# A change to a kernel

A Trainium2 kernel in raw Bass. Each change is traced through the code before it is run; then its result is given, and at the end why.

## The inputs

From the reference program:

~~~python
D_MODEL = 1024
BATCH = 1
SEQ = 1024
DEPTH = 2
DEC_BATCH = 8
DEC_SEQ = 8
PAST_LEN = 512
PAGE_SIZE = 128
N_A_LAYERS = DEPTH // 2
N_B_LAYERS = DEPTH - N_A_LAYERS
D_RNN = (D_MODEL * 5) // 4
RG_BLOCKS = 16
RG_BLOCK_W = D_RNN // RG_BLOCKS
RG_CONV_W = 4
RG_C = 8.0
N_HEADS = 16
HEAD_DIM = 64
Q_BLOCK = 128
D_FF = 3 * D_MODEL
FFN_CONV_W = 3
EPS = 1e-6
kernel_name = 'yoco_rglru_fox_convffn_step'
~~~

The reference program's inputs, by name, type and shape:

~~~text
x_prompt: float32 [1, 1024, 1024]
x_sample: float32 [8, 8, 1024]
c_prompt: float32 [1, 1024]
c_sample: float32 [8, 1024]
cache_k: float32 [40, 128, 16, 64]
cache_v: float32 [40, 128, 16, 64]
cache_logf: float32 [40, 128, 16]
page_table: int32 [8, 4]
state_rglru_conv: float32 [1, 8, 3, 1280]
state_rglru_h: float32 [1, 8, 1280]
state_ffn_conv: float32 [2, 8, 2, 6144]
mod_w: float32 [2, 1024, 6144]
mod_b: float32 [2, 6144]
norm_mix_g: float32 [2, 1024]
norm_ffn_g: float32 [2, 1024]
rg_w_in: float32 [1, 1024, 2560]
rg_conv_w: float32 [1, 4, 1280]
rg_conv_b: float32 [1, 1280]
rg_wa: float32 [1, 16, 80, 80]
rg_ba: float32 [1, 1280]
rg_wx: float32 [1, 16, 80, 80]
rg_bx: float32 [1, 1280]
rg_lambda: float32 [1, 1280]
rg_w_out: float32 [1, 1280, 1024]
kv_norm_g: float32 [1024]
kv_mod_w: float32 [1024, 2048]
kv_mod_b: float32 [2048]
kv_w: float32 [1024, 2064]
kv_b_f: float32 [16]
fa_wq: float32 [1, 1024, 1024]
fa_wo: float32 [1, 1024, 1024]
ffn_w_up: float32 [2, 1024, 6144]
ffn_conv_w: float32 [2, 3, 6144]
ffn_conv_b: float32 [2, 6144]
ffn_w_down: float32 [2, 3072, 1024]
final_norm_g: float32 [1024]
~~~

## The kernel

This version passes the check below. Parts that the changes do not touch are left out, as marked.

~~~python
from contextlib import ExitStack, contextmanager
import concourse.bass as bass
from concourse import mybir
ALU = mybir.AluOpType
ACT = mybir.ActivationFunctionType
F32 = mybir.dt.float32
F32R = mybir.dt.float32r
BF16 = mybir.dt.bfloat16
AX_X = mybir.AxisListType.X
P = 128
D = 1024
KT = D // P
SEQ = 1024
NB, TD = 8, 8
TS = NB * TD
PAD = 2
S0 = SEQ + PAD
T = S0 + TS
# ... lines 19 to 27 left out
NH, HD = 16, 64
# ... lines 29 to 32 left out
LOGS = HD + 4
RING = 4
TILE_QT = ((7, 6, 1, 0), (5, 4, 3, 2))
BLOCKS = ((0, 1, 6, 7), (2, 3, 4, 5))
STEPS = (8, 6)
AHEAD = ((0, 1, 3, 5), (0, 1, 2, 4))
GROUPS = 2 * NH
# ... lines 40 to 43 left out
STEP0 = [sum(STEPS[x % 2] for x in range(g)) for g in range(GROUPS + 1)]
UNIT = KT * P
# ... lines 46 to 63 left out
class Count:
    def __init__(self, sem, n=0):
        self.sem, self.n, self.loop = sem, n, 0
    def next(self, k=1):
        self.n += k
        return self.n + self.loop
    def now(self):
        return self.n + self.loop
@contextmanager
def rounds(eng, trips, per):
    before = [(c, c.n, c.loop) for c in per]
    with eng.Fori(0, trips) as i:
        for c, k in per.items():
            c.loop = c.loop + i * k
        yield i
    for c, n, loop in before:
        assert c.n - n == per[c], (c.sem, c.n - n, per[c])
        c.n, c.loop = n + per[c] * trips, loop
def trunk(nc, I, O):
# ... lines 83 to 85 left out
    def at(name, off, shape, dt=F32):
        size = 4 if dt != BF16 else 2
        for s in shape[1:]:
            size *= s
        placed.append(off + size)
        assert off + size <= 212832, (name, off + size)
        return nc.alloc_sbuf_tensor_at(name, shape, dt, offset=B0 + off, align_bytes=4)
# ... lines 93 to 100 left out
    TB = T * 4
    O_X, O_HN, O_R3, O_W, O_C = 0, KT * TB, 3 * KT * TB, 3 * KT * TB + 65408, 3 * KT * TB + 65408 + 6 * UNIT * 4
# ... lines 103 to 159 left out
    assert placed[-1] <= O_R3 + 2 * GC * TB
# ... lines 161 to 172 left out
    XC = at("XC", O_R3, [P, RH, T])
    YG = at("YG", O_R3 + RH * TB, [P, RT, T])
    YH = at("YH", O_HN, [P, RT, T], F32R)
    YL = at("YL", O_HN + RT * TB, [P, RT, T], F32R)
    YHF = at("YHF", O_HN, [P, RT, T])
    def gate_buffers(half, j):
        if j % 2 == 0:
            return RS1[:], RI1[:], RQ1[:], RA1[:]
        return [(YHF if half else YG)[:, RH + n, :] for n in range(4)]
    f = Area(O_R3, O_W)
# ... lines 183 to 188 left out
    FST = f("FST", [P, 2 * FT, 2 * NV])
    FCW = f("FCW", [P, 2 * FT, 4])
    XS = f("XS", [P, 2, TS])
    kv = Area(O_R3, O_W)
    STG = kv("STG", [P, 2, T])
    SHI = kv("SHI", [P, 2, SEQ], F32R)
    SLO = kv("SLO", [P, 2, SEQ], F32R)
    LZ = kv("LZ", [NH, T])
    LA = kv("LA", [NH, T])
    LE = kv("LE", [NH, T])
# ... lines 199 to 221 stand in the diff
    a = Area(O_HN + KT * TB, O_R3)
    KB0 = a("KB0", [P, KT, KEYS])
    VB = a("VB", [P, NPG, D])
    b = Area(O_R3 + KT * TB, O_W)
    KB = [KB0[:], b("KB1", [P, KT, KEYS])[:]]
    w2 = Area(O_W, O_C)
    QX = w2("QX", [P, 2, KT * (P + 16)])
    SSB = w2("SSB", [P, 2, KEYS])
    SS = [SSB[:, e, :] for e in range(2)]
    VN = w2("VN", [TS, D])[:]
    CUMX = [CUMM[:], w2("CUMN", [P, KEYS])[:]]
    OS = b("OS", [P, D])
    PTS = b("PTS", [P, NPG + 1, P])
    LFP = CUMM[:, 0:PAST]
    OH = at("OH", O_R3, [P, KT, T], F32R)
# ... lines 237 to 243 stand in the diff
    names = """w_raw0 w_raw1 pool_hi split_done used_pe used_act used_dve ready0 ready1 free0 free1
        mw0 mw1 mw2 mw3 mw_used consts filled sigmoid silu mods_psum mods_row mods_turned mods_tile mods_done lam_exp sp_done x_in
# ... lines 246 to 254 stand in the diff
    def bc_t(ap):
        return ap.unsqueeze(2).broadcast_to([ap.shape[0], NB, TD])
    def req(ap):
        return ap.rearrange("p (b t) -> p b t", b=NB)
    def three(ap):
        return ap.rearrange("p (b x) -> p b x", b=3)
    def prompt(slot, rows=P):
        return three(PS[0:rows, SLOT[slot]:SLOT[slot] + 1536])[:, :, 0:PC]
    def sample(slot, rows=P):
        o = SLOT[slot] + 1024 + PC
        return PS[0:rows, o:o + TS]
    block = ctx.enter_context(nc.Block())
    @block.sync
    def _(sp):
        def weights(first, units, peel):
            k = 0
            if peel:
                for u in range(2):
                    sp.dma_start(WRAW[:, u, :], I["wstream"][u]).then_inc(S[f"w_raw{u}"], 16)
                k = 1
            with sp.Fori(k, units // 2) as i:
                for u in range(2):
                    sp.wait_ge(S["split_done"], first + i * 2 + u - 1)
                    sp.dma_start(WRAW[:, u, :], I["wstream"][i * 2 + first + u]).then_inc(S[f"w_raw{u}"], 16)
        for dst, src in ((CT, "cT"), (MODB, "mod_b"), (NGAIN, "gains"), (ID, "ident"), (CQ, "mask"),
                         (RGP, "rg_par"), (H0, "rg_h0"), (KVB, "kv_b"), (EA, "pick_head"), (BM, "req_rows"), (MQ, "pick_q")):
            sp.dma_start(dst[:], I[src]).then_inc(S["consts"], 16)
        for v in range(4):
            sp.dma_start(MW[v], I["mod_w"][v]).then_inc(S[f"mw{v}"], 16)
        sp.dma_start(X[:], I["xT"].rearrange("k p t -> p k t")).then_inc(S["x_in"], 16)
        with sp.Fori(1, MT // (2 * MB)) as i:
            for v in range(4):
                sp.wait_ge(S["mods_psum" if v % 2 else "mw_used"], i * 2 + (v // 2 - 1))
                sp.dma_start(MW[v], I["mod_w"][i * 4 + v]).then_inc(S[f"mw{v}"], 16)
        weights(0, UNITS_1, True)
        sp.wait_ge(S["lf_out"], 16)
        sp.wait_ge(S["cum_out"], 32)
        for k in range(NB):
            sp.dma_start(LFN[16 * k:16 * k + 16, :], O["lf"][:, S0 + TD * k:S0 + TD * k + TD])\
              .then_inc(S["lfn_in"], 16)
        for k in range(NB):
            for g in range(NPG):
                page = sp.value_load(I["page_table"][0:1, k * NPG + g:k * NPG + g + 1], min_val=0,
                                     max_val=I["cache_k"].shape[0] - 1)
                sp.dma_start(LFP[16 * k:16 * k + 16, g * PAGE:(g + 1) * PAGE],
                             I["cache_lf"][page]).then_inc(S["lfp_in"], 16)
        sp.wait_ge(S["const_rows"], 1)
        for n in range(2):
            sp.wait_ge(S[f"v_out{n}"], KT // 2 * 16 + 16)
            sp.wait_ge(S[f"split_out{n}"], KT * 64 + 64)
        sp.wait_ge(S["q_ready"], 2)
        sp.dma_start(MKS[:], I["mask_new"]).then_inc(S["sconst"], 16)
        def head_in(h):
            e = h % 2
            if h > 1:
                sp.wait_ge(S["s_ready"], 8 * (h - 1))
            for t, rows, src in ((Q1, 0, QSC[h, 0]), (K1, 0, KSC[h, 0]), (Q1, HD, QSC[h, 0]), (K1, HD, KSC[h, 1]),
                                 (Q2, 0, QSC[h, 1]), (K2, 0, KSC[h, 0])):
# ... lines 313 to 329 stand in the diff
        def keys(e, where, scored=None):
            for g, page in enumerate(where):
                if g == 0 and scored is not None:
                    sp.wait_ge(S["sc_psum"], scored)
                sp.dma_start(KB[e][:, :, g * PAGE:(g + 1) * PAGE], I["cache_k"][page]).then_inc(S[f"kb_in{e}"], 16)
        def values(where, weighed=None):
            for g, page in enumerate(where):
                if g == 0 and weighed is not None:
                    sp.wait_ge(S["sc_o"], weighed)
                sp.dma_start(VB[:, g, :], I["cache_v"][page]).then_inc(S["vb_in"], 16)
        first = pages(0)
        sp.wait_ge(S["weighed"], STEP0[GROUPS])
        keys(0, first)
        for e in range(2):
            sp.dma_start(KB[e][:, :, PAST:KEYS], O["kv"][0:KT, :, S0:T].rearrange("k p t -> p k t"))\
              .then_inc(S[f"new_k{e}"], 16)
        sp.dma_start(OS[:, 0:KT * TS],
# ... lines 347 to 349 left out
        with sp.Fori(0, NB // 2 - 1) as i:
# ... lines 351 to 354 left out
        sp.wait_ge(S["os_ready"], 1)
        weights(UNITS_1, UNITS_2, False)
    @block.gpsimd
    def _(pool):
# ... lines 359 to 362 left out
        raw, hi = [Count(S["w_raw0"]), Count(S["w_raw1"])], Count(S["pool_hi"])
        used = {"A": Count(S["used_act"]), "D": Count(S["used_dve"]), "P": Count(S["used_pe"])}
        def split(u, who):
# ... lines 366 to 368 left out
            pool.tensor_tensor(WH[:, u, :], WRAW[:, u, :], ZERO[:].broadcast_to([P, UNIT]),
                               ALU.add).then_inc(hi.sem, 1)
            pool.wait_ge(hi.sem, hi.next())
            pool.tensor_tensor(WL[:, u, :], WRAW[:, u, :], WH[:, u, :].bitcast(F32),
                               ALU.subtract).then_inc(S["split_done"], 1)
# ... lines 374 to 376 left out
        order = [("AA", RT), ("PD", KT), ("AA", GC), (group, NG - 1), ("DD", KT // 4), ("DD", 1), ("AA", KT),
                 ("AA", KT // 2 - 1), None, ("AA", 1), ("DD", KT // 2), ("AA", GC), (group, NG - 1),
                 ("DD", KT // 4 - 1)]
        assert 2 + sum(len(o[0]) * o[1] for o in order if o) == UNITS_1 + UNITS_2
        def output_low(p):
            pool.wait_ge(S["o_split0"], p + 1)
            pool.tensor_tensor(OL[:, p, 0:SEQ], OT[:], OH[:, p, 0:SEQ].bitcast(F32), ALU.subtract)\
                .then_inc(S["o_ready"], 1)
        def attention():
            for g in range(GROUPS):
                for a, qt in enumerate(TILE_QT[g % 2]):
                    t = 4 * g + a
                    pool.wait_ge(S["inv_done"], t + 1)
                    tile, o = weights_of(g, qt)
                    L = (qt + 1) * P
                    pool.tensor_tensor(tile[:, o:o + L], tile[:, o:o + L], RIN[:, t % 8:t % 8 + 1].broadcast_to([P, L]),
                                       ALU.mult).then_inc(S["p_normed"], 1)
# ... lines 394 to 406 left out
    def _(pe):
        split = Count(S["split_done"])
        free = [Count(S["free0"]), Count(S["free1"])]
        ready = [S["ready0"], S["ready1"]]
# ... lines 411 to 425 left out
        def unit_job(u, xh, xl, fresh=None):
            pe.wait_ge(split.sem, split.next())
            pe.wait_ge(free[u].sem, free[u].next())
# ... lines 429 to 437 left out
        def norm():
            pe.wait_ge(acc.sem, acc.next(KT))
            pe.wait_ge(free[0].sem, free[0].next())
# ... lines 441 to 473 left out
        for half in range(2):
            proj(HH, HL, RH, None if half else hn)
            for j in range(RH):
                kk = [k - RH * half for k in GATE_IN[RH * half + j]]
                pe.wait_ge(xc.sem, RH * half + max(kk) + 1)
                gw = gate_w[(RH * half + j) % 2]
                pe.wait_ge(gw.sem, gw.next(16))
                for u in range(2):
                    pe.wait_ge(free[u].sem, free[u].next())
                    for n, k in enumerate(kk):
                        for c, (lo, hi) in enumerate(PIECES):
                            mm = pe.matmul(PS[:, SLOT[u] + 512 * c:SLOT[u] + 512 * c + hi - lo], GW[:, (RH * half + j) % 2, u, n, :],
                                           XC[:, k, lo:hi], start=(n == 0), stop=(n == len(kk) - 1))
                    mm.then_inc(ready[u], 1)
        y = Count(S["y_ready"])
        def out_pair(fresh=None):
            for s in range(2):
                pe.wait_ge(free[s].sem, free[s].next())
                for u in range(2):
                    pe.wait_ge(split.sem, split.next())
# ... lines 494 to 500 left out
        with rounds(pe, KT // 2 - 1, {split: 4, free[0]: 1, free[1]: 1}):
            out_pair()
        def ffn():
            def up(pairs, fresh=None):
                proj(HH, HL, pairs, fresh)
            def down():
                chunks = act_chunk.next(GC)
                with rounds(pe, 2, {split: 2, free[0]: 2, free[1]: 2}):
                    pe.wait_ge(act_chunk.sem, chunks)
                    for u in range(2):
                        pe.wait_ge(split.sem, split.next())
                        for s in range(2):
                            pe.wait_ge(free[s].sem, free[s].next())
# ... lines 514 to 517 left out
            with rounds(pe, NG - 1, {split: 12, free[0]: 8, free[1]: 8, act_chunk: GC}):
                for u in range(2):
                    unit_job(u, HH, HL)
                down()
                up(GC - 1)
            down()
        norm()
        ffn()
        norm()
        pe.wait_ge(split.sem, split.next())
        pe.wait_ge(free[0].sem, free[0].next())
# ... lines 529 to 547 stand in the diff
            turn_values(0)
        turn_values(1)
        proj(HH, HL, KT // 2, hn)
        def scores(g, a):
            h, e, qt, t = g // 2, g // 2 % 2, TILE_QT[g % 2][a], 4 * g + a
            o, L, q = 1024 * (t % 2), (qt + 1) * P, slice(qt * P, qt * P + P)
            if g % 2 == 0 and a == 0:
                pe.wait_ge(S[f"kq_in{e}"], 128 * (h // 2 + 1))
            if t > 1:
                pe.wait_ge(S["exp_done"], t - 1)
            for lo in range(0, L, 512):
                hi = min(L, lo + 512)
                pe.matmul(PS[:, o + lo:o + hi], Q1[e][:, q], K1[e][:, lo:hi], start=True, stop=False)
                pe.matmul(PS[:, o + lo:o + hi], Q2[e][0:LOGS, q], K2[e][0:LOGS, lo:hi], start=False, stop=True)
            pe.matmul(PS[:, o + L - P:o + L], IDB[:], MSKB[:], start=False, stop=True, skip_group_check=True)\
              .then_inc(S["s_ready"], 1)
        def turn_weights(g, i):
            st, kt = STEP0[g] + i, key_tile(g, i)
            o, due = 2048 + 512 * (st % 2), 4 - first_column(g, i) // P
# ... lines 567 to 573 stand in the diff
                    mm = pe.transpose(PS[:, o + n * P:o + (n + 1) * P], tile[:, w_ + kt * P:w_ + (kt + 1) * P], ID[:])
            mm.then_inc(S["turned"], 1)
# ... lines 576 to 590 stand in the diff
        for g in range(GROUPS):
            for i in range(STEPS[g % 2]):
                turn_weights(g, i)
                if g + 1 < GROUPS and i in AHEAD[g % 2]:
                    scores(g + 1, AHEAD[g % 2].index(i))
                if i < 2 and g:
                    weigh(g - 1, STEPS[(g - 1) % 2] - 2 + i)
                if i == 3:
                    weigh(g, 0)
                    weigh(g, 1)
                if i > 3:
                    weigh(g, i - 2)
        for i in range(2):
            weigh(GROUPS - 1, STEPS[1] - 2 + i)
        pe.wait_ge(S["o_taken"], GROUPS)
        pe.wait_ge(S["vst_in"], 16)
        for k in range(KT):
            mm = pe.transpose(PS[0:TS, 2048 + k * P:2048 + (k + 1) * P], OS[:, k * TS:(k + 1) * TS], ID[:])
        mm.then_inc(S["vn_psum"], 1)
        pe.wait_ge(S["cumm_ready"], 1)
        pe.matmul(PS[:, 0:TS], EA[:], CNM[:].rearrange("p b t -> p (b t)"), start=True, stop=True)\
          .then_inc(S["cq_psum"], 1)
        pe.wait_ge(S["cq_done"], 1)
# ... lines 614 to 616 left out
        vbi, qx, scp, scpt, outs, turned_back = (Count(S[n]) for n in ("vb_in", "qx_ready", "sc_p", "sc_pt", "sc_done",
                                                                       "sc_os"))
        kbi = [Count(S["kb_in0"]), Count(S["kb_in1"])]
# ... lines 620 to 634 left out
        def turn(e, drawn=True):
# ... lines 636 to 640 left out
            pe.transpose(PS[0:TS, 2560:2560 + P], SS[e][:, PAST:KEYS], ID[:]).then_inc(S["sc_ptp"], 1)
# ... lines 642 to 678 left out
        pe.wait_ge(S["os_ready"], 1)
        pe.wait_ge(S["o_ready"], KT)
# ... lines 681 to 685 left out
    def _(act):
        ready, free = [Count(S["ready0"]), Count(S["ready1"])], [S["free0"], S["free1"]]
        sq_free, x_done, var, tn = Count(S["dve_acc"]), Count(S["x_done"]), Count(S["dve_var"]), Count(S["dve_tn"])
        me = Count(S["act_self"])
# ... lines 690 to 693 left out
        def chain(ins):
            ins.then_inc(me.sem, 1)
            act.wait_ge(me.sem, me.next())
# ... lines 697 to 735 left out
        for half in range(2):
            if half:
                act.wait_ge(S["pair_free"], 2 + RH - 1)
            with rounds(act, RH, {ready[0]: 1, ready[1]: 1, conv_free: 1}) as j:
# ... lines 740 to 744 left out
                act.activation(ru[:, :, 3:3 + TD], req(sample(0)), ACT.Copy).then_inc(free[0], 1)
                got(1)
                act.activation(three(YG[:, j + RH * half, 0:S0]), prompt(1), ACT.Gelu_apprx_tanh)
                act.activation(YG[:, j + RH * half, S0:T], sample(1), ACT.Gelu_apprx_tanh).then_inc(free[1], 1)
            for j in range(RH):
# ... lines 750 to 754 left out
                act.activation(rs[:, S0:T], sample(0), ACT.Sigmoid, bias=RGP[:, jt, 5:6]).then_inc(free[0], 1)
                act.wait_ge(ready[1].sem, ready[1].next())
                act.activation(three(ri[:, 0:S0]), prompt(1), ACT.Sigmoid, bias=RGP[:, jt, 6:7])
                act.activation(ri[:, S0:T], sample(1), ACT.Sigmoid, bias=RGP[:, jt, 6:7]).then_inc(free[1], 1)
                if jt + 2 < RT:
                    act.dma_start(GW[:, jt % 2], I["rg_gate_w"][jt + 2]).then_inc(S[f"gate_w{jt % 2}"], 16)
                act.wait_ge(free[0], ready[0].now() + 1)
                act.wait_ge(free[1], ready[1].now() + 1)
# ... lines 763 to 767 left out
                if half:
                    act.activation(YH[:, j, :], YG[:, j, :], ACT.Copy).then_inc(S["y_hi"], 1)
# ... lines 770 to 772 left out
        with act.Fori(RH, RT) as k:
            act.activation(YH[:, k, :], YG[:, k, :], ACT.Copy).then_inc(S["y_hi"], 1)
# ... lines 775 to 781 left out
        def ffn(layer):
            def chunk(n, c):
                act.wait_ge(act_rdy.sem, act_rdy.next())
                for s in range(2):
# ... lines 786 to 788 left out
                    act.activation(fu[:, :, 2:2 + TD], req(sample(s)), ACT.Copy)
                    act.activation(fu[:, :, 0:2], FHALO[:, n + FT * s, :].rearrange("p (b t) -> p b t", b=NB), ACT.Copy)
                    par = dict(scale=FCW[:, n + FT * s, 2:3], bias=FCW[:, n + FT * s, 3:4])
                    act.activation(three(FC[:, s, 0:S0]), prompt(s), ACT.Identity, **par)
                    act.activation(FC[:, s, S0:T], sample(s), ACT.Identity, **par).then_inc(free[s], 1)
# ... lines 794 to 796 left out
                act.activation(AH[:, c, :], FC[:, 0, :], ACT.Copy).then_inc(S["f_hi"], 1)
# ... lines 798 to 805 left out
            with rounds(act, GC, ones) as c:
                chunk(c, c)
            with rounds(act, NG - 1, {ready[0]: 8, ready[1]: 8, act_rdy: GC, conv: GC, prod: GC}) as g:
                chunk(g * GC + GC, 0)
                down()
                with rounds(act, GC - 1, ones) as c:
# ... lines 812 to 820 left out
        ready[0].next()
        act.wait_ge(free[0], ready[0].now() + 1)
        chain(act.activation(LA[:], LZ[:], ACT.Abs))
        chain(act.activation(LE[:], LA[:], ACT.Exp, scale=-1.0))
        act.activation(LE[:], LE[:], ACT.Ln, bias=ONES[0:NH, 0:1]).then_inc(S["lf_e"], 1)
        act.wait_ge(S["lf_ready"], 1)
        act.dma_start(O["lf"], LF[:]).then_inc(S["lf_out"], 16)
        act.wait_ge(S["lf_ready"], 4)
        act.dma_start(NCS[:, 0, :], LH[:].bitcast(F32)).then_inc(S["cum_out"], 16)
        act.dma_start(NCS[:, 1, :], LL[:].bitcast(F32)).then_inc(S["cum_out"], 16)
# ... lines 831 to 837 stand in the diff
            act.activation(STG[:, s, S0:T], sample(s), ACT.Copy).then_inc(me.sem, 1)
            act.wait_ge(me.sem, me.next())
            act.dma_start(where, STG[:, s, :]).then_inc(out[s].sem, 16)
        def halves_out(s, to, i):
            act.wait_ge(free[s], ready[s].now() + 1)
            for half in range(2):
                src = (SLO if half else SHI)
                for e in range(2):
                    act.dma_start(to[i * 4 + (2 * s + e), half], src[HD * e:HD * e + HD, s, :].bitcast(F32))\
                       .then_inc(parts[s].sem, 16)
        with rounds(act, KT // 2, {ready[0]: 1, ready[1]: 1, me: 2} | {o: 16 for o in out} | {o: 64 for o in parts}) as i:
            for s in range(2):
                got(s)
                act.wait_ge(parts[s].sem, parts[s].next(64))
                act.activation(three(SHI[:, s, :]) if SEQ % 3 == 0 else SHI[:, s, 0:2 * PC].rearrange("p (b x) -> p b x", b=2),
                               prompt(s)[:, 0:2, :], ACT.Copy)
                act.activation(SHI[:, s, 2 * PC:SEQ], prompt(s)[:, 2, 0:SEQ - 2 * PC], ACT.Copy).then_inc(S["k_hi"], 1)
                staged(s, O["kv"][i * 2 + s])
                act.sem_inc(S["k_hi"], 1)
                halves_out(s, KSC, i)
        for n in range(2):
            act.wait_ge(parts[n].sem, parts[n].now() + 64)
# ... lines 860 to 870 stand in the diff
            act.sem_inc(free[s], 1)
            act.sem_inc(S["v_staged"], 1)
# ... lines 873 to 879 stand in the diff
            value_unit(1, i * 2 + 3)
            values_split(0, i * 2 + 2)
        values_split(1, KT - 1)
        for n in range(2):
            act.wait_ge(out[n].sem, out[n].now() + 16)
            act.wait_ge(vout[n].sem, vout[n].now() + 16)
        act.wait_ge(S["lf_out"], 16)
        norm(3, sums=False)
        act.wait_ge(S["dve_lo"], 4 * KT + 1)
        with rounds(act, KT // 2, {ready[0]: 1, ready[1]: 1} | {o: 64 for o in parts}) as i:
            for s in range(2):
                got(s)
                act.wait_ge(parts[s].sem, parts[s].next(64))
                act.activation(SHI[:, s, 0:2 * PC].rearrange("p (b x) -> p b x", b=2), prompt(s)[:, 0:2, :], ACT.Copy,
                               scale=float(HD) ** -0.5)
                act.activation(SHI[:, s, 2 * PC:SEQ], prompt(s)[:, 2, 0:SEQ - 2 * PC], ACT.Copy, scale=float(HD) ** -0.5)
# ... lines 896 to 908 stand in the diff
            L = (qt + 1) * P
            act.wait_ge(S["max_done"], t + 1)
            if g > 1 and a == 0:
# ... lines 912 to 923 stand in the diff
        for a in range(4):
# ... lines 925 to 938 stand in the diff
        act.activation(VN, PS[0:TS, 2048:2048 + D], ACT.Copy).then_inc(S["vn_ready"], 1)
        nm, scp, sco = Count(S["sc_nm"]), Count(S["sc_ptp"]), Count(S["sc_o"])
        def exps(e):
            act.wait_ge(nm.sem, nm.next())
            act.activation(SS[e], SS[e], ACT.Exp, bias=NM[:, e:e + 1], accum_out=SUM[:, e:e + 1])\
               .then_inc(S["sc_exp"], 1)
        def turned():
            act.wait_ge(scp.sem, scp.next())
            act.activation(PTS[:, 0:NPG, :].rearrange("p g q -> p (g q)"), PS[:, 2048:2048 + PAST], ACT.Copy)
            act.activation(PTS[0:TS, NPG, :], PS[0:TS, 2560:2560 + P], ACT.Copy).then_inc(S["sc_pt"], 1)
        def weighed():
            act.wait_ge(sco.sem, sco.next())
            act.activation(OS[:], PS[:, 3072:4096], ACT.Copy).then_inc(S["sc_os"], 1)
        exps(0)
        with rounds(act, NB // 2 - 1, {nm: 2, scp: 2, sco: 2}):
            for e in range(2):
                turned()
                exps(1 - e)
                weighed()
        turned()
        exps(1)
        weighed()
        turned()
        weighed()
        act.wait_ge(S["sc_done"], NB)
        act.activation(OH[:, :, S0:T], OSMP[:], ACT.Copy).then_inc(S["o_hi"], 1)
        for s in range(2):
            ready[s].next(KT // 2)
        act.wait_ge(S["os_ready"], 1)
# ... lines 968 to 970 left out
        hi, yo = Count(S["act_hi"], 5 * KT), [Count(S["y_out0"]), Count(S["y_out1"])]
        for u in range(2):
            act.sem_inc(yo[u].sem, 16)
        with rounds(act, KT // 2, {tn: 2, hi: 2, yo[0]: 16, yo[1]: 16}) as i:
            for u in range(2):
                act.wait_ge(tn.sem, tn.next())
                act.wait_ge(yo[u].sem, yo[u].next(16))
                act.activation(YO[:, u, :], TN[:, u, :], ACT.Copy, scale=NGAIN[:, 5, bass.ds(i * 2 + u, 1)])\
# ... lines 979 to 984 left out
    def _(dve):
        ready, free = [Count(S["ready0"]), Count(S["ready1"])], [S["free0"], S["free1"]]
        sq, root, hi = Count(S["act_sq"]), Count(S["act_root"]), Count(S["act_hi"])
        accs, los = Count(S["dve_acc"], 2), Count(S["dve_lo"], 1)
        me = Count(S["dve_self"])
        TT, TSC, STT = dve.tensor_tensor, dve.tensor_scalar, dve.scalar_tensor_tensor
        def chain(ins):
            ins.then_inc(me.sem, 1)
            dve.wait_ge(me.sem, me.next())
        def got(s):
            dve.wait_ge(ready[s].sem, ready[s].next())
        def add_square(u):
            dve.wait_ge(sq.sem, sq.next())
            TT(ACC[:], ACC[:], SQ[:, u, :], ALU.add).then_inc(accs.sem, 1)
            dve.wait_ge(accs.sem, accs.next())
        def rms():
            got(0)
            TSC(three(ACC[:, 0:S0]), prompt(0), 1.0 / D, EPS, ALU.mult, ALU.add)
            TSC(ACC[:, S0:T], sample(0), 1.0 / D, EPS, ALU.mult, ALU.add).then_inc(S["dve_var"], 1)
            dve.wait_ge(var.sem, var.next())
            dve.sem_inc(free[0], 1)
# ... lines 1006 to 1009 left out
        def normed(n, k, u):
            if not NORMS[n]:
                TT(TN[:, u, :], X[:, k, :], RS[:], ALU.mult).then_inc(S["dve_tn"], 1)
                return
            dve.wait_ge(los.sem, los.now())
# ... lines 1015 to 1018 left out
            TT(s, s, bc_t(MOD[:, sh + k, 1:NV]), ALU.add).then_inc(S["dve_tn"], 1)
        def low(n, k, u):
            dve.wait_ge(hi.sem, hi.next())
            if NORMS[n]:
                TT(HL[:, k, :], TN[:, u, :], HH[:, k, :].bitcast(F32), ALU.subtract).then_inc(los.sem, 1)
# ... lines 1024 to 1037 left out
        def residual(s, k, gate, per_unit=1):
# ... lines 1039 to 1041 left out
            TT(req(XS[:, s, :]), req(sample(s)), bc_t(MOD[:, gate + k, 1:NV]), ALU.mult)\
              .then_inc(me.sem, 1)
            STT(three(X[:, k, 0:S0]), prompt(s), MOD[:, gate + k, 0:1], three(X[:, k, 0:S0]),
                ALU.mult, ALU.add).then_inc(free[s], 1)
            dve.wait_ge(me.sem, me.next())
            TT(X[:, k, S0:T], X[:, k, S0:T], XS[:, s, :], ALU.add).then_inc(S["x_done"], 1)
# ... lines 1048 to 1057 left out
        TT(CT[:], CT[:], SG[:], ALU.mult).then_inc(S["silu"], 1)
# ... lines 1059 to 1074 left out
        dve.sem_inc(free[0], 1)
# ... lines 1076 to 1079 left out
        rows_in, turned = Count(S["mods_psum"]), Count(S["mods_turned"])
        def rows(e):
            dve.wait_ge(rows_in.sem, rows_in.next())
            dve.tensor_copy(MROW[:, e, :], PS[0:NV, 3072 + 512 * e:3584 + 512 * e]).then_inc(S["mods_row"], 1)
        def turned_tiles(b, e):
            dve.wait_ge(turned.sem, turned.next())
# ... lines 1086 to 1118 left out
        dve.sem_inc(free[1], 1)
# ... lines 1120 to 1131 left out
        for half in range(2):
            if half:
                dve.wait_ge(ready[1].sem, ready[1].now())
            with rounds(dve, RH, {ready[0]: 1, ready[1]: 1, me: 7}) as j:
                jt = j + RH * half
                ready[0].next(), ready[1].next()
                dve.wait_ge(free[0], ready[0].now() + 1)
                ru = RU[:, 3 + S0:WU].rearrange("p (b t) -> p b t", b=NB)
                xp, xs = XC[:, j, 0:S0], req(XC[:, j, S0:T])
                TSC(xp, RU[:, 0:S0], RGP[:, jt, 0:1], RGP[:, jt, 4:5], ALU.mult, ALU.add).then_inc(me.sem, 1)
                TSC(xs, ru[:, :, 0:TD], RGP[:, jt, 0:1], RGP[:, jt, 4:5], ALU.mult, ALU.add).then_inc(me.sem, 1)
                me.next(2)
                for k in (1, 2, 3):
                    dve.wait_ge(me.sem, me.now())
                    STT(xp, RU[:, k:k + S0], RGP[:, jt, k:k + 1], xp, ALU.mult, ALU.add).then_inc(me.sem, 1)
                    STT(xs, ru[:, :, k:k + TD], RGP[:, jt, k:k + 1], xs, ALU.mult, ALU.add)\
                        .then_inc(me.sem if k < 3 else S["xc_ready"], 1)
# ... lines 1149 to 1152 left out
            for j in range(RH):
# ... lines 1154 to 1157 left out
                STT(rs, ra, 1.0, rs, ALU.add, ALU.mult).then_inc(me.sem, 1)
                TT(ri, ri, XC[:, j, :], ALU.mult).then_inc(me.sem, 1)
                dve.wait_ge(me.sem, me.next(2))
# ... lines 1161 to 1165 left out
                TT(b0, b0, B0H0[:], ALU.add).then_inc(me.sem, 1)
                dve.memset(a0, 0.0).then_inc(me.sem, 1)
                dve.wait_ge(me.sem, me.next(2))
# ... lines 1169 to 1171 left out
                TT(YG[:, jt, :], YG[:, jt, :], rq, ALU.mult).then_inc(S["pair_free"], 1)
                if half:
                    dve.wait_ge(yhi.sem, yhi.next())
                    TT(YL[:, j, :], YG[:, j, :], YH[:, j, :].bitcast(F32), ALU.subtract).then_inc(S["y_ready"], 1)
# ... lines 1176 to 1200 left out
        def ffn(layer):
# ... lines 1202 to 1206 left out
            def taps(n):
                for s in range(2):
                    got(s)
                    dve.wait_ge(free[s], ready[s].now() + 1)
                    idx = n + FT * s
                    fu = FU[:, s, 2 + S0:WF].rearrange("p (b t) -> p b t", b=NB)
                    STT(FC[:, s, 0:S0], FU[:, s, 1:1 + S0], FCW[:, idx, 1:2], FC[:, s, 0:S0], ALU.mult, ALU.add)\
                        .then_inc(me.sem, 1)
                    STT(req(FC[:, s, S0:T]), fu[:, :, 1:1 + TD], FCW[:, idx, 1:2], req(FC[:, s, S0:T]),
                        ALU.mult, ALU.add).then_inc(me.sem, 1)
# ... lines 1217 to 1219 left out
                    dve.wait_ge(me.sem, me.now())
                    STT(FC[:, s, 0:S0], FU[:, s, 0:S0], FCW[:, idx, 0:1], FC[:, s, 0:S0], ALU.mult, ALU.add)
                    STT(req(FC[:, s, S0:T]), fu[:, :, 0:TD], FCW[:, idx, 0:1], req(FC[:, s, S0:T]),
                        ALU.mult, ALU.add).then_inc(S["f_conv"] if s == 0 else me.sem, 1)
                me.next()
            def finish(c):
                dve.wait_ge(gel.sem, gel.next())
                dve.wait_ge(me.sem, me.now())
                TT(FC[:, 0, :], FC[:, 0, :], FC[:, 1, :], ALU.mult).then_inc(S["f_prod"], 1)
                dve.wait_ge(fhi.sem, fhi.next())
                TT(AL[:, c, :], FC[:, 0, :], AH[:, c, :].bitcast(F32), ALU.subtract).then_inc(S["act_ready"], 1)
# ... lines 1231 to 1236 left out
            with rounds(dve, NG - 1, {ready[0]: 8, ready[1]: 8, me: GC * 5 + KT,
# ... lines 1238 to 1241 left out
                with rounds(dve, GC - 1, ones) as c:
# ... lines 1243 to 1252 left out
        TSC(three(LZ[:, 0:S0]), prompt(0, NH), KVB[:], None, ALU.add)
        TSC(LZ[:, S0:T], sample(0, NH), KVB[:], None, ALU.add).then_inc(free[0], 1)
        dve.wait_ge(free[0], ready[0].now() + 1)
        dve.wait_ge(S["lf_e"], 1)
        STT(LF[:], LZ[:], 0.0, LE[:], ALU.min, ALU.subtract).then_inc(S["lf_ready"], 1)
        dve.wait_ge(S["lf_ready"], 1)
        dve.tensor_tensor_scan(CUM[:], ONES[0:NH, 0:1].broadcast_to([NH, SEQ]), LF[:, 0:SEQ], 0.0,
                               ALU.mult, ALU.subtract).then_inc(S["lf_ready"], 1)
        dve.wait_ge(S["lf_ready"], 2)
        dve.tensor_copy(LH[:], CUM[:]).then_inc(S["lf_ready"], 1)
        dve.wait_ge(S["lf_ready"], 3)
        TT(LL[:], CUM[:], LH[:].bitcast(F32), ALU.subtract).then_inc(S["lf_ready"], 1)
        k_hi = Count(S["k_hi"])
        def keys_low(s):
            got(s)
            dve.wait_ge(k_hi.sem, k_hi.next(2))
            TT(SLO[:, s, 0:2 * PC].rearrange("p (b x) -> p b x", b=2), prompt(s)[:, 0:2, :],
               SHI[:, s, 0:2 * PC].rearrange("p (b x) -> p b x", b=2).bitcast(F32), ALU.subtract)
            TT(SLO[:, s, 2 * PC:SEQ], prompt(s)[:, 2, 0:SEQ - 2 * PC], SHI[:, s, 2 * PC:SEQ].bitcast(F32),
               ALU.subtract).then_inc(free[s], 1)
        def queries_low(s):
            got(s)
            dve.wait_ge(k_hi.sem, k_hi.next(2))
            c = float(HD) ** -0.5
            STT(SLO[:, s, 0:2 * PC].rearrange("p (b x) -> p b x", b=2), prompt(s)[:, 0:2, :], c,
                SHI[:, s, 0:2 * PC].rearrange("p (b x) -> p b x", b=2).bitcast(F32), ALU.mult, ALU.subtract)
            STT(SLO[:, s, 2 * PC:SEQ], prompt(s)[:, 2, 0:SEQ - 2 * PC], c, SHI[:, s, 2 * PC:SEQ].bitcast(F32),
                ALU.mult, ALU.subtract).then_inc(free[s], 1)
# ... lines 1281 to 1295 stand in the diff
            dve.wait_ge(S[f"kv_out{n}"], KT * 16 + 16)
            dve.wait_ge(S[f"v_out{n}"], KT // 2 * 16 + 16)
        dve.wait_ge(S["lf_out"], 16)
        dve.wait_ge(S["cum_out"], 32)
        norm(3, sums=False)
        with rounds(dve, KT // 2, {ready[0]: 1, ready[1]: 1, k_hi: 4}):
            for s in range(2):
                queries_low(s)
        dve.wait_ge(S["q_ready"], 2)
        for n in range(2):
# ... lines 1306 to 1308 left out
        rows = slice(HD, LOGS)
        for s in range(2):
            for x, c in ((K2[s], -1.0), (Q2[s], 1.0)):
                ins = TSC(x[rows, :], ONES[rows, 0:1].broadcast_to([LOGS - HD, SEQ]), c, None, ALU.mult)
        ins.then_inc(S["const_rows"], 1)
        def maxima(g, a):
            qt, t = TILE_QT[g % 2][a], 4 * g + a
            dve.wait_ge(S["s_ready"], t + 1)
            dve.tensor_reduce(NEGM[:, t % 8:t % 8 + 1], PS[:, 1024 * (t % 2):1024 * (t % 2) + (qt + 1) * P], AX_X, ALU.max,
                              negate=True).then_inc(S["max_done"], 1)
        def inverse(g, a):
# ... lines 1320 to 1340 stand in the diff
                inverse(0, a - 1)
# ... lines 1342 to 1355 stand in the diff
        chain(dve.tensor_tensor_scan(CUMS[:, 0:PAST], ONES[:, 0:1].broadcast_to([P, PAST]), LFP, 0.0, ALU.mult, ALU.add))
        chain(dve.tensor_tensor_scan(CN[:], ONES[:, 0:TD], LFN[:], CUMS[:, PAST - 1:PAST], ALU.mult, ALU.add))
        chain(dve.tensor_copy(req(CUMS[:, PAST:KEYS]), CN[:].unsqueeze(1).broadcast_to([P, NB, TD])))
        TT(CNM[:], CN[:].unsqueeze(1).broadcast_to([P, NB, TD]), bc_t(BM[:]), ALU.mult).then_inc(S["cumm_ready"], 1)
        chain(dve.memset(QX[:], 0.0))
        dve.wait_ge(S["cq_psum"], 1)
        chain(TT(CQT[:], req(PS[:, 0:TS]), MQ[:].unsqueeze(1).broadcast_to([P, NB, TD]), ALU.mult))
        dve.tensor_reduce(CQS[:], CQT[:], AX_X, ALU.add).then_inc(S["cq_done"], 1)
        dve.wait_ge(S["cq_done"], 1)
        dve.wait_ge(S["sconst"], 16)
        scps, scex, scd = Count(S["sc_psum"]), Count(S["sc_exp"]), Count(S["sc_diag"])
        def queries(k, e):
            for hv in range(2):
                rows = slice(HD * hv, HD * hv + HD)
                dve.tensor_copy(QX[rows, e, :].rearrange("p (k x) -> p k x", x=P + 16)[:, :, 8 * hv:8 * hv + 8],
                                QS[rows, :, bass.ds(k * TD, TD)])
            TSC(CUMX[e], CUMS[:], BM[:, bass.ds(k, 1)], None, ALU.mult).then_inc(S["qx_ready"], 1)
        def output(k):
            dve.wait_ge(scd.sem, scd.next())
            for hv in range(2):
                rows = slice(HD * hv, HD * hv + HD)
                ins = dve.tensor_copy(OSMP[rows, :, bass.ds(k * TD, TD)],
                                      PS[rows, 2560:2560 + P]
                                      .rearrange("p (k x) -> p k x", x=16)[:, :, 8 * hv:8 * hv + 8])
            ins.then_inc(S["sc_done"], 1)
        def softmax(k, e, ahead=True, before=True):
            nm, ri = NM[:, e:e + 1], RI[:, e:e + 1]
            dve.wait_ge(scps.sem, scps.next())
            chain(TSC(SS[e].rearrange("p (h c) -> p h c", h=2),
                      PS[:, 1024 * e:1024 * e + 1024].rearrange("p (h c) -> p h c", h=2)[:, :, 0:KEYS // 2],
                      CQS[:, bass.ds(k, 1)], None, ALU.add))
            chain(TT(SS[e][:, PAST:PAST + TS], SS[e][:, PAST:PAST + TS], MKS[:, k, :], ALU.add))
# ... lines 1388 to 1393 left out
            if before:
                output(k - 2)
        queries(0, 0)
        queries(1, 1)
        softmax(0, 0, before=False)
        softmax(1, 1, before=False)
# ... lines 1400 to 1407 left out
        TT(OL[:, :, S0:T], OSMP[:], OH[:, :, S0:T].bitcast(F32), ALU.subtract).then_inc(S["os_ready"], 1)
# ... lines 1409 to 1415 left out
def _layouts(d):
# ... lines 1417 to 1433 left out
    def ffn(l):
        up, dn = a["ffn_w_up"][l], a["ffn_w_down"][l]
        def pair(n):
# ... lines 1437 to 1530 left out
~~~

## The check

Each version is built for the chip and then run in the instruction-level simulator with its race detector on. The run must end, and the outputs must be finite and agree with the reference within bounds. A version can fail by a data race, a semaphore race, a deadlock, NaN or inf, wrong values, a read of memory that it has not written, or a refusal by the build. The simulator fills memory that was never written with NaN and refuses most reads of bytes that still belong to an earlier tile. The race detector takes semaphore waits and drains, with what follows from them, as order. Queue order serves between TensorE's matmuls and transposes, except in the row-tile case below; on another engine it does not order a compute instruction's write after an earlier compute instruction's read, whatever the distance. It also counts as data races, when nothing orders them, two engines on one PSUM bank and 32-partition quadrant, reads included; two matmuls from different row tiles of one tiling mode into one bank and quadrant; and two Pool instructions in which different Q7 cores both read or both write the same 16 partitions, the cores being counted from each operand's start partition. A wait on an engine's compute instruction covers its earlier compute instructions. Most reads of SBUF or PSUM bytes last written under another tensor's name are refused, padding included.

## Change 1, to the kernel above

~~~diff
--- before.py
+++ after.py
@@ -199,23 +199,23 @@
     LF = kv("LF", [NH, T])
     LH = kv("LH", [NH, SEQ], F32R)
     LL = kv("LL", [NH, SEQ], F32R)
-    VSP = at("VSP", O_R3 + 2 * TB, [P, 2, 2, KT, 2 * HD], F32R)
+    VSP = at("VSP", O_R3 + 2 * TB, [P, 2, KT, P])
     a = Area(O_HN + KT * TB, O_R3)
     K1, Q1, K2, Q2 = [[a(f"{name}_{e}", [P, SEQ], F32R) for e in range(2)] for name in ("K1", "Q1", "K2", "Q2")]
     b = Area(O_R3 + KT * TB, O_W)
     PX = b("PX", [P, 2304])
     PY = b("PY", [P, 2304])
-    VS = [b(f"VS_{e}", [P, KT, 2 * HD], F32R) for e in range(2)]
+    VS = [b(f"VS_{e}", [P, KT, P]) for e in range(2)]
     QS = b("QS", [P, KT, TS])
     w2 = Area(O_W, O_C)
-    PH = w2("PH", [P, RING, 512], F32R)
-    PL = w2("PL", [P, RING, 512], F32R)
+    PT = w2("PT", [P, RING, 512])
     OT = w2("OT", [P, SEQ])
-    T1 = w2("T1", [P, 512])
-    OSMP = w2("OSMP", [P, KT, TS])
+    OSMP = at("OSMP", O_W + 22528, [P, KT, TS])
     NEGM = at("NEGM", CQ_OFF, [P, 8])
     SUMS = at("SUMS", CQ_OFF + 32, [P, 8])
     RIN = at("RIN", CQ_OFF + 64, [P, 8])
+    def weights_out(eng, st):
+        eng.wait_ge(S["pt_dve" if st % 2 else "pt_act"], st // 2 + 1)
     def weights_of(g, qt):
         return (PY if g % 2 else PX), sum((x + 1) * P for x in BLOCKS[g % 2][:BLOCKS[g % 2].index(qt)])
     KEYS = PAST + TS
@@ -237,7 +237,7 @@
     OL = at("OL", O_HN, [P, KT, T], F32R)
     KSC = nc.dram_tensor("k_split", [NH, 2, HD, SEQ], F32, kind="Internal").ap()
     QSC = nc.dram_tensor("q_split", [NH, 2, HD, SEQ], F32, kind="Internal").ap()
-    VSC = nc.dram_tensor("v_split", [NH, P, KT * 2 * HD], F32, kind="Internal").ap()
+    VSC = nc.dram_tensor("v_turned_rows", [KT, P, KT * P], F32, kind="Internal").ap()
     NCS = nc.dram_tensor("logs", [NH, 2, SEQ], F32, kind="Internal").ap()
     PS = ctx.enter_context(nc.psum_tensor("PS", [P, 8 * 512], F32))
     SLOT = (0, 1536)
@@ -246,9 +246,9 @@
         act_sq dve_acc dve_var act_root act_hi dve_tn dve_lo act_self dve_self
         rg_halo gate_w0 gate_w1 conv_free xc_ready act_tanh act_sqrt pair_free
         y_hi y_ready x_done x_back rst_out ffn_in ffn_out f_conv f_gelu f_prod f_hi act_ready
-        kv_out0 kv_out1 k_hi split_out0 split_out1 v_staged v_turned v_hi v_lo v_out0 v_out1 lf_e lf_ready lf_out cum_out q_ready
-        const_rows kq_in0 kq_in1 v_in0 v_in1 s_ready max_done exp_done inv_done p_normed turned p_hi p_lo weighed
-        o_half o_taken o_split0 os_ready cq_psum cq_done
+        kv_out0 kv_out1 k_hi split_out0 split_out1 v_staged v_turned v_kept v_out0 v_out1 lf_e lf_ready lf_out cum_out q_ready
+        const_rows kq_in0 kq_in1 v_in0 v_in1 s_ready max_done exp_done inv_done p_normed turned pt_act pt_dve weighed
+        o_taken o_split0 os_ready cq_psum cq_done
         lfp_in lfn_in kb_in0 kb_in1 vb_in new_k0 new_k1 vst_in vn_psum vn_ready qx_ready cumm_ready
         sc_psum sc_nm sc_exp sc_p sc_ptp sc_pt sc_o sc_os sc_diag sc_done sconst o_hi o_ready y_out0 y_out1""".split()
     S = {n: ctx.enter_context(nc.semaphore(n)) for n in names}
@@ -313,17 +313,18 @@
                 sp.dma_start(t[e][rows:rows + HD, :].bitcast(F32), src).then_inc(S[f"kq_in{e}"], 16)
             sp.dma_start(K2[e][HD:HD + 2, :].bitcast(F32), NCS[h]).then_inc(S[f"kq_in{e}"], 16)
             sp.dma_start(Q2[e][HD + 2:LOGS, :].bitcast(F32), NCS[h]).then_inc(S[f"kq_in{e}"], 16)
-        def values_in(h):
-            if h > 1:
-                sp.wait_ge(S["weighed"], STEP0[2 * (h - 1)])
-            sp.dma_start(VS[h % 2][:].rearrange("p k c -> p (k c)").bitcast(F32), VSC[h]).then_inc(S[f"v_in{h % 2}"], 16)
+        def values_in(pair):
+            if pair > 1:
+                sp.wait_ge(S["weighed"], STEP0[4 * (pair - 1)])
+            sp.dma_start(VS[pair % 2][:].rearrange("p k c -> p (k c)"), VSC[pair]).then_inc(S[f"v_in{pair % 2}"], 16)
         head_in(0)
         head_in(1)
         values_in(0)
         values_in(1)
         for h in range(2, NH):
             head_in(h)
-            values_in(h)
+            if h % 2 == 0:
+                values_in(h // 2)
         def pages(k):
             return [sp.value_load(I["page_table"][0:1, bass.ds(k * NPG + g, 1)], min_val=0,
                                   max_val=I["cache_k"].shape[0] - 1) for g in range(NPG)]
@@ -529,19 +530,19 @@
         job(0, tiles(WH, 0), tiles(WL, 0), HH, HL, range(KT), fresh=hn).then_inc(ready[0], 1)
         split.next()
         proj(HH, HL, KT // 2)
-        v_staged, v_lo = Count(S["v_staged"]), Count(S["v_lo"], -1)
+        v_staged, v_kept = Count(S["v_staged"]), Count(S["v_kept"], -1)
         def turn_values(u, first=False):
             pe.wait_ge(v_staged.sem, v_staged.next())
-            v_lo.next()
+            v_kept.next()
             if not first:
-                pe.wait_ge(v_lo.sem, v_lo.now())
+                pe.wait_ge(v_kept.sem, v_kept.now())
             for k in range(KT):
                 mm = pe.transpose(PS[:, 3072 + k * P:3072 + (k + 1) * P], STG[:, u, k * P:(k + 1) * P], ID[:])
             mm.then_inc(S["v_turned"], 1)
         unit_job(0, HH, HL)
         unit_job(1, HH, HL)
         turn_values(0, first=True)
-        with rounds(pe, KT // 2 - 1, {split: 2, free[0]: 1, free[1]: 1, v_staged: 2, v_lo: 2}):
+        with rounds(pe, KT // 2 - 1, {split: 2, free[0]: 1, free[1]: 1, v_staged: 2, v_kept: 2}):
             unit_job(0, HH, HL)
             turn_values(1)
             unit_job(1, HH, HL)
@@ -567,7 +568,7 @@
             if i == 0 or due > 4 - first_column(g, i - 1) // P:
                 pe.wait_ge(S["p_normed"], 4 * g + due)
             if st > 1:
-                pe.wait_ge(S["p_lo"], st - 1)
+                weights_out(pe, st - 2)
             for n, qt in enumerate(BLOCKS[g % 2]):
                 if qt >= kt:
                     tile, w_ = weights_of(g, qt)
@@ -576,15 +577,13 @@
         def weigh(g, i):
             st, e, kt, lo = STEP0[g] + i, g // 2 % 2, key_tile(g, i), first_column(g, i)
             o = 3072 + 512 * (g % 2)
-            if g % 2 == 0 and i == 0:
-                pe.wait_ge(S[f"v_in{e}"], 16 * (g // 4 + 1))
+            if g % 4 == 0 and i == 0:
+                pe.wait_ge(S[f"v_in{g // 4 % 2}"], 16 * (g // 8 + 1))
             if i == 0 and g > 1:
                 pe.wait_ge(S["o_taken"], g - 1)
-            pe.wait_ge(S["p_lo"], st + 1)
-            pe.matmul(PS[:, o + lo:o + 512], VS[e][:, kt, :], PH[:, st % RING, lo:512], start=(i == 0), stop=False,
-                      skip_group_check=True)
-            pe.matmul(PS[:, o + lo:o + 512], VS[e][:, kt, :], PL[:, st % RING, lo:512], start=False, stop=True,
-                      skip_group_check=True).then_inc(S["weighed"], 1)
+            weights_out(pe, st)
+            pe.matmul(PS[HD * e:HD * e + HD, o + lo:o + 512], VS[g // 4 % 2][:, kt, HD * e:HD * e + HD], PT[:, st % RING, lo:512],
+                      start=(i == 0), stop=True, skip_group_check=True).then_inc(S["weighed"], 1)
         pe.wait_ge(S["q_ready"], 2)
         for a in range(4):
             scores(0, a)
@@ -831,7 +830,7 @@
         out = [Count(S[f"kv_out{n}"]) for n in range(2)]
         parts = [Count(S[f"split_out{n}"]) for n in range(2)]
         vout = [Count(S[f"v_out{n}"]) for n in range(2)]
-        v_turned, v_lo = Count(S["v_turned"]), Count(S["v_lo"])
+        v_turned, v_kept = Count(S["v_turned"]), Count(S["v_kept"])
         def staged(s, where):
             act.wait_ge(out[s].sem, out[s].next(16))
             act.activation(three(STG[:, s, 0:S0]), prompt(s), ACT.Copy)
@@ -860,11 +859,10 @@
         def values_split(u, pair):
             act.wait_ge(v_turned.sem, v_turned.next())
             act.wait_ge(vout[u].sem, vout[u].next(16))
-            act.activation(VSP[:, u].rearrange("p e k c -> p k e c")[:, :, :, 0:HD],
-                           PS[:, 3072:4096].rearrange("p (k e c) -> p k e c", k=KT, e=2), ACT.Copy).then_inc(S["v_hi"], 1)
-            act.wait_ge(v_lo.sem, v_lo.next())
-            act.dma_start(VSC[bass.ds(pair * 2, 2)].rearrange("e p x -> p e x"),
-                          VSP[:, u].rearrange("p e k c -> p e (k c)").bitcast(F32)).then_inc(vout[u].sem, 16)
+            act.activation(VSP[:, u].rearrange("p k c -> p (k c)"), PS[:, 3072:4096], ACT.Copy).then_inc(v_kept.sem, 1)
+            act.wait_ge(v_kept.sem, v_kept.next())
+            act.dma_start(VSC[bass.ds(pair, 1)].rearrange("e p x -> p (e x)"),
+                          VSP[:, u].rearrange("p k c -> p (k c)")).then_inc(vout[u].sem, 16)
         def value_unit(s, j):
             got(s)
             staged(s, O["kv"][j + KT])
@@ -873,7 +871,7 @@
         value_unit(0, 0)
         value_unit(1, 1)
         values_split(0, 0)
-        with rounds(act, KT // 2 - 1, {ready[0]: 1, ready[1]: 1, me: 2, v_turned: 2, v_lo: 2}
+        with rounds(act, KT // 2 - 1, {ready[0]: 1, ready[1]: 1, me: 2, v_turned: 2, v_kept: 2}
                     | {o: 16 for o in out} | {o: 16 for o in vout}) as i:
             value_unit(0, i * 2 + 2)
             values_split(1, i * 2 + 1)
@@ -896,13 +894,14 @@
                 act.activation(QS[:, i * 2 + s, :], sample(s), ACT.Copy, scale=float(HD) ** -0.5).then_inc(S["k_hi"], 2)
                 halves_out(s, QSC, i)
         act.drain().then_inc(S["q_ready"], 2)
-        def weights_hi(g, i):
+        def weights_turned(g, i):
             st, lo = STEP0[g] + i, first_column(g, i)
-            o = 2048 + 512 * (st % 2)
-            act.wait_ge(S["turned"], st + 1)
-            if st >= RING:
-                act.wait_ge(S["weighed"], st - RING + 1)
-            act.activation(PH[:, st % RING, lo:512], PS[:, o + lo:o + 512], ACT.Copy).then_inc(S["p_hi"], 1)
+            if st % 2 == 0:
+                o = 2048 + 512 * (st % 2)
+                act.wait_ge(S["turned"], st + 1)
+                if st >= RING:
+                    act.wait_ge(S["weighed"], st - RING + 1)
+                act.activation(PT[:, st % RING, lo:512], PS[:, o + lo:o + 512], ACT.Copy).then_inc(S["pt_act"], 1)
         def exps(g, a):
             qt, t = TILE_QT[g % 2][a], 4 * g + a
             tile, o = weights_of(g, qt)
@@ -912,12 +911,15 @@
                 act.wait_ge(S["turned"], STEP0[g - 1])
             act.activation(tile[:, o:o + L], PS[:, 1024 * (t % 2):1024 * (t % 2) + L], ACT.Exp,
                            bias=NEGM[:, t % 8:t % 8 + 1], accum_out=SUMS[:, t % 8:t % 8 + 1]).then_inc(S["exp_done"], 1)
-        def output_half(g):
-            rows, other = (slice(HD, P), slice(0, HD)) if g // 2 % 2 else (slice(0, HD), slice(HD, P))
+        def output(g):
+            rows = slice(HD, P) if g // 2 % 2 else slice(0, HD)
+            o = 3072 + 512 * (g % 2)
+            blocks = OT[rows, :].rearrange("p (a x) -> p a x", a=4)
             act.wait_ge(S["weighed"], STEP0[g + 1])
-            if g:
-                act.wait_ge(S["o_taken"], g)
-            act.activation(T1[rows, :], PS[other, 3072 + 512 * (g % 2):3584 + 512 * (g % 2)], ACT.Copy).then_inc(S["o_half"], 1)
+            if g % 4 == 0 and g:
+                act.wait_ge(S["o_ready"], g // 4)
+            act.activation(blocks[:, 1:3, :] if g % 2 else blocks[:, 0:4:3, :],
+                           PS[rows, o:o + 512].rearrange("p (a x) -> p a x", a=2), ACT.Copy).then_inc(S["o_taken"], 1)
         def output_hi(p):
             act.wait_ge(S["o_taken"], 4 * p + 4)
             act.activation(OH[:, p, 0:SEQ], OT[:], ACT.Copy).then_inc(S["o_split0"], 1)
@@ -925,14 +927,14 @@
             exps(0, a)
         for g in range(GROUPS):
             for i in range(STEPS[g % 2]):
-                weights_hi(g, i)
+                weights_turned(g, i)
                 if g + 1 < GROUPS and i - 1 in AHEAD[g % 2]:
                     exps(g + 1, AHEAD[g % 2].index(i - 1))
                 if i == 2 and g:
-                    output_half(g - 1)
+                    output(g - 1)
                 if i == 4 and g and g % 4 == 0:
                     output_hi(g // 4 - 1)
-        output_half(GROUPS - 1)
+        output(GROUPS - 1)
         output_hi(KT - 1)
         act.wait_ge(S["o_ready"], KT)
         act.wait_ge(S["vn_psum"], 1)
@@ -1281,15 +1283,6 @@
         with rounds(dve, KT // 2, {ready[0]: 1, ready[1]: 1, k_hi: 4}):
             for s in range(2):
                 keys_low(s)
-        v_hi = Count(S["v_hi"])
-        def values_low(u):
-            dve.wait_ge(v_hi.sem, v_hi.next())
-            split = VSP[:, u].rearrange("p e k c -> p k e c")
-            TT(split[:, :, :, HD:2 * HD], PS[:, 3072:4096].rearrange("p (k e c) -> p k e c", k=KT, e=2),
-               split[:, :, :, 0:HD].bitcast(F32), ALU.subtract).then_inc(S["v_lo"], 1)
-        with rounds(dve, KT // 2, {v_hi: 2}):
-            for u in range(2):
-                values_low(u)
         for s in range(2):
             ready[s].next(KT // 2)
         for n in range(2):
@@ -1320,21 +1313,14 @@
             t = 4 * g + a
             dve.wait_ge(S["exp_done"], t + 1)
             dve.reciprocal(RIN[:, t % 8:t % 8 + 1], SUMS[:, t % 8:t % 8 + 1]).then_inc(S["inv_done"], 1)
-        def weights_lo(g, i):
+        def weights_turned(g, i):
             st, lo = STEP0[g] + i, first_column(g, i)
-            o = 2048 + 512 * (st % 2)
-            dve.wait_ge(S["p_hi"], st + 1)
-            TT(PL[:, st % RING, lo:512], PS[:, o + lo:o + 512], PH[:, st % RING, lo:512].bitcast(F32), ALU.subtract)\
-                .then_inc(S["p_lo"], 1)
-        def output(g):
-            rows = slice(HD, P) if g // 2 % 2 else slice(0, HD)
-            blocks = OT[rows, :].rearrange("p (a x) -> p a x", a=4)
-            half = lambda ap: ap.rearrange("p (a x) -> p a x", a=2)
-            dve.wait_ge(S["o_half"], g + 1)
-            if g % 4 == 0 and g:
-                dve.wait_ge(S["o_ready"], g // 4)
-            TT(blocks[:, 1:3, :] if g % 2 else blocks[:, 0:4:3, :], half(PS[rows, 3072 + 512 * (g % 2):3584 + 512 * (g % 2)]), half(T1[rows, :]), ALU.add)\
-                .then_inc(S["o_taken"], 1)
+            if st % 2:
+                o = 2048 + 512 * (st % 2)
+                dve.wait_ge(S["turned"], st + 1)
+                if st >= RING:
+                    dve.wait_ge(S["weighed"], st - RING + 1)
+                dve.tensor_copy(PT[:, st % RING, lo:512], PS[:, o + lo:o + 512]).then_inc(S["pt_dve"], 1)
         for a in range(4):
             maxima(0, a)
             if a:
@@ -1342,14 +1328,11 @@
         inverse(0, 3)
         for g in range(GROUPS):
             for i in range(STEPS[g % 2]):
-                weights_lo(g, i)
+                weights_turned(g, i)
                 if g + 1 < GROUPS and i in AHEAD[g % 2]:
                     maxima(g + 1, AHEAD[g % 2].index(i))
                 if g + 1 < GROUPS and i - 1 in AHEAD[g % 2]:
                     inverse(g + 1, AHEAD[g % 2].index(i - 1))
-                if i == 2 and g:
-                    output(g - 1)
-        output(GROUPS - 1)
         dve.wait_ge(S["o_ready"], KT)
         dve.wait_ge(S["lfp_in"], NB * NPG * 16)
         dve.wait_ge(S["lfn_in"], NB * 16)
~~~

### Trace

1. Hunks in order.
 - Buffers: `VSP` and `VS` become plain F32; `PH`/`PL` give way to one `PT` of RING=4 slots; `T1` goes; `OSMP` is pinned at `O_W + 22528`; `weights_out` is new.
 - DRAM: `VSC` becomes `[KT, P, KT*P]`. Semaphores: `v_kept`, `pt_act`, `pt_dve` replace `v_hi`, `v_lo`, `p_hi`, `p_lo`, `o_half`.
 - SP: `values_in` runs per pair of heads.
 - PE: value turns wait on `v_kept`; `turn_weights` waits on `weights_out`; `weigh` is one matmul into 64 partitions.
 - ACT: one copy per value pair, even weight steps, and `output(g)` into `OT`.
 - DVE: `values_low` and `output` go; odd weight steps stay.

2. Space. Old w2 order: PH 8192 + PL 8192 + OT 4096 + T1 2048 = 22528, then OSMP. The pin therefore gives the same offset, and 22528 + 2048 = 24576 = 6·UNIT·4, the exact end at `O_C`. PT is 0..8191 and OT 8192..12287. The later occupants are QX 9216, SSB 4608, VN 4096 and CUMN 2304, ending at 20224, clear of OSMP. VS stays 4096 bytes per buffer. VSP shrinks from 16384 to 8192 and now covers nearly the same bytes as SHI.

3. VSP against SHI. Does the first value copy overwrite a SHI still being stored? Before it, `act.wait_ge(parts[n].sem, parts[n].now() + 64)` waits for the key stores, and those stores followed DVE's `free[s]`. In the other direction, queries write SHI after `vout[n].now() + 16`. DVE loses `values_low`, but still waits `v_out{n}` at KT//2*16+16 = 80 before touching SLO. Closed.

4. Value turns. PE starts `v_kept` at -1: the first turn does not wait, the second waits for 1, the last (eighth) for 7. ACT increments `v_kept` with the copy out of banks 6 and 7, so each overwrite follows the prior evacuation. ACT waits on the same count before its DMA. `rounds` declares 2 on both engines, and each body calls twice. Stores: u=0 has 1+3 = 4, u=1 has 3+1 = 4, so 64 plus the initial 16 matches 80. The eighth copy precedes `q_ready` on ACT, which PE awaits before the first weigh.

5. Layout. A turned pair gives token rows and k*128 + channel columns, with two heads in the 128 channels. `VSC[bass.ds(pair, 1)]` rearranged to `p (e x)` has e=1, so each row is 1024 contiguous floats, as VSP's `p (k c)` is. SP reads `VSC[pair]` whole into VS, so every byte is written under VS before a read. Head h = g//2 uses pair g//4 and columns HD*e to HD*e+63: the right half.

6. `values_in` reuse. Pair 2 waits for `weighed` at STEP0[4] = 28, the end of groups 0..3, which are pair 0. Pair 7 waits for STEP0[24] = 168, the end of pair 5. PE asks `v_in` at g=0 for 16 on buffer 0, g=4 for 16 on buffer 1, g=8 for 32 on buffer 0, g=28 for 64 on buffer 1. Pairs 1, 3, 5, 7 give buffer 1 exactly 64. Does SP's wait starve `head_in`? At h=4, `s_ready` 24 comes first, then `weighed` 28; PE weighs group 3 long before it needs head 5. No.

7. `weigh`. The stationary operand is [128, 64] F32, the moving operand F32, and the output is partitions 0..63 or 64..127 of bank 6 or 7. The Trainium skill says the column tile follows the output's start partition, with 64 permitted. K is 128 in both, so no distinct row tiles arise. The start clears bits over bank × written quadrants: quadrants 0–1 or 2–3. If i=0 starts at a nonzero column, the columns of later steps have clear bits and are overwritten first, then accumulated. Each 64-row output has one group open per bank and half. Reuse of the bank by g waits `o_taken` at g-1, meaning `output(g-2)` is done.

8. PT and transposition banks. All STEP0 values are even (0, 8, 14, 22, ...), so parity equals i's parity. Step 0: ACT, bank 4, slot 0, `pt_act` 1. Step 1: DVE, bank 5, slot 1, `pt_dve` 1. Step 2: PE first waits `pt_act` ≥ 1, the same bank's evacuation. Step 5: DVE waits `weighed` ≥ 2, covering slot 1's step-1 reader. The last step, 223, needs `pt_dve` ≥ 112, its 112th odd step. ACT and DVE never read one bank here, and each `weigh` waits for its own step.

9. Can these waits close a loop? At group start S, PE's turn i=2 needs the evacuation of S, which needs `weighed` S-3. Weighs at the prior group's last steps reached S-2 (8-step: `weigh(g,5)`; 6-step: `weigh(g,3)`). Turn i=6 needs the evacuation of S+4, hence `weighed` S+1, supplied at i=3. `output(g-1)` at ACT i=2 needs `weighed` S, which PE reaches at i=1 without anything later from ACT. `scores(g+1,2)` needs only `exps(g+1,0)`, issued by ACT at i=1. No cycle.

10. `output` on ACT. `output(4)` at g=5, i=2 waits `o_ready` ≥ 1; `output_hi(0)` was issued at g=4, i=4, so Pool's `o_split0` is available. Pool's exact placement of `output_low` is in left-out lines. DVE formerly blocked at the same g and i after `inverse(6,1)`; ACT now blocks after `exps(6,1)`, so tiles of group 6 from 2 on are withheld at the same point. OT is overwritten only after `o_ready`, which covers both Pool's read and ACT's own earlier read through `o_split0`. `output_hi` waits `o_taken` 4p+4, a completion wait on ACT's writes. Rows match between PS and OT: a=0,3 for blocks 0,1,6,7 and a=1,2 for 2..5.

11. Removed DVE waits. NEGM slot t%8: `maxima(t)` waits `s_ready`, behind PE's `exp_done` t-1. SUMS: `exps(t)` waits `max_done` t+1, after the inverse of t-8 in DVE's queue. RIN: the inverse follows `exps`, which waits for turns of group g-2 and thus `p_normed`. DVE's QX memset over PT comes after `o_ready` KT, hence after the last weigh. All still ordered.

12. Values. P is no longer split into hi and lo, but the product is F32 by F32 as with `GW` and `XC`, so no term is lost. The riskiest new access is `weigh` into partitions 64..127 while PT has two writers; `weights_out(pe, st)` and `o_taken` close it. The remaining doubt is the builder's handling of the size-one merge and the 64-wide column tile. The forecast is a pass.

Verdict before the run: it passes the check (chance of passing: 80 in 100).

### Result

The version failed with a data race.

~~~text
RaceCondition: Single-core race (core 0)
WRITE(VS_1_140) without proper synchronization with prior op WRITE(VS_1_140) that updates v_in1 to 16, but this WRITE only waited on v_in1 >= 0. Both are SDMA packets (numbered per (queue, engine) ring, over the whole run, in the order their producers registered them): prior is packets on HWDGE queue of SP (qSPDynamicHW) engines 0,1,2,3,4,5,6,7,8,9,10,11,12,13,14,15 (#260 on engine 0); current is packets on HWDGE queue of SP (qSPDynamicHW) engines 0,1,2,3,4,5,6,7,8,9,10,11,12,13,14,15 (#269 on engine 0): same ring (engine 0), but no packet from #260 up to (not including) #269 carries DMB or WB [cut]
Prior Instruction I-856 :  SP DMACopy out=[dt.float32@VS_1_140_set:[[1024, 128], [1, 1024]]] in=[dt.float32@v_turned_rows_set+131072:[[1024, 128], [1, 1024]]] queue=qSPDynamicHW mode=Copy oob_is_err=True cce_op=AluOpType.bypass single_packet=False ant_dge_precooked=True  update:S[v_in1]+=16
Current Instruction I-866 :  SP DMACopy out=[dt.float32@VS_1_140_set:[[1024, 128], [1, 1024]]] in=[dt.float32@v_turned_rows_set+131072:[[1024, 128], [1, 1024]]] queue=qSPDynamicHW mode=Copy oob_is_err=True cce_op=AluOpType.bypass single_packet=False ant_dge_precooked=True  update:S[v_in1]+=16
~~~

## Trying a fix

The message names two writes of VS_1, I-856 and I-866, both from v_turned_rows at offset 131072. One pair holds P*KT*P = 131072 floats, so both load pair 1. The straight-line `values_in(1)` issues the first. In the loop, h = 2 gives `values_in(h // 2)`, again `values_in(1)`; `if pair > 1` adds no wait, hence "v_in1 >= 0". The message is cut after "DMB or WB". Replacing heads by pairs set this off: `values_in(h)` once continued at 2, whereas the loop now begins at 1. Step 6 misses the duplicate: `v_in1` would end at 80, not 64. A repair can load each pair once. Removing the straight-line call leaves pairs 1..7 to the loop; waiting for the first load would keep the extra 16.

~~~diff
--- before.py
+++ after.py
@@ -321,5 +321,4 @@
         head_in(1)
         values_in(0)
-        values_in(1)
         for h in range(2, NH):
             head_in(h)
~~~

Pair 1 is now issued once, after `head_in(2)` waits for `s_ready` 8, which the scores of groups 0 and 1 supply; PE first needs that pair at g=4. Buffer 1 receives pairs 1, 3, 5, 7, so `v_in1` ends at 64, matching the waits. Each reuse waits for `weighed`, behind PE's wait on the earlier load. A later fault in the half-width `weigh` or in Pool's left-out order could still show; a pass is likely. Chance of passing: 87 in 100.

The patched version passed the check.

The run confirms that loading pair 1 once satisfies the check; the patched version was not run on a chip. The patch cures the fault: the surplus transfer and its 16 counts are gone, and no wait was added. It keeps the whole change except that pair 1's load is no longer issued up front: SP now issues it after `head_in(2)` and so behind the wait for `s_ready` 8.

## Why change 1 failed

The Trainium skill's DMA page decides: sharing a queue or engine does not order a DMA's write after an earlier DMA's write; a wait on the earlier one's completion semaphore does. Before the change, `values_in(h)` met each head once, and `if h > 1:` guarded every reload.

On a chip (not run) the bytes are identical, but the extra 16 lets `v_in1` reach 32 before pair 3 arrives, so PE's wait at g=12 no longer protects it.

The trace in hindsight. Step 6 went wrong: "Pairs 1, 3, 5, 7 give buffer 1 exactly 64". It went straight to pair 2 without running the loop's first trip. With that trip, buffer 1 gets pairs 1, 1, 3, 5, 7: five loads against PE's last wait of 64. The repeat was visible in the diff, where the calls before the loop stay as they were and the argument inside it changes from h to `h // 2`.

The forecast of a pass in step 12 placed its remaining doubt in the size-one merge and the 64-wide column tile; the patched version keeps both and passes. Recounted, steps 2, 4 and 8 hold in their figures for space, `v_kept`, `pt_act` and `pt_dve`.

To carry over. When a loop that loads once per item is made to load once per pair, list the arguments of every call, the ones before the loop included, and compare the total increments per buffer with the consumer's last wait.
